# A change to a kernel

A Trainium2 kernel in raw Bass. Each change is traced through the code before it is run; then its result is given, and at the end why.

## The inputs

From the reference program:

~~~python
D_MODEL = 1024
BATCH = 1
SEQ = 256
DEPTH = 1
SSD_INNER = 2 * D_MODEL
SSD_HEAD_DIM = 64
SSD_HEADS = SSD_INNER // SSD_HEAD_DIM
SSD_GROUPS = 8
SSD_HEADS_PER_GROUP = SSD_HEADS // SSD_GROUPS
SSD_STATE = 128
SSD_CONV = 4
SSD_CHUNK = 128
SSD_CONV_DIM = SSD_INNER + 2 * SSD_GROUPS * SSD_STATE
SC_WIDTH = D_MODEL
SC_KERNEL = 3
N_EXPERTS = 64
TOP_K = 8
N_EXPERT_GROUPS = 8
TOPK_EXPERT_GROUPS = 4
D_EXPERT = 256
ROUTED_SCALE = 2.5
MOE_BLOCK = 128
LN_EPS = 1e-5
RMS_EPS = 1e-5
ALPHA = (2.0 * DEPTH) ** 0.25
BETA = (8.0 * DEPTH) ** -0.25
_IN_SIZES = (SSD_INNER, SSD_CONV_DIM, SSD_HEADS, SC_WIDTH, SC_WIDTH, SC_WIDTH, D_MODEL, D_MODEL)
IN_COLS = int(sum(_IN_SIZES))
IN_SPLITS = [int(v) for v in np.cumsum(_IN_SIZES)[:-1]]
DEPTH_2 = 2
HEAD_DIM = 64
FOX_HEADS = 8
FOX_WIDTH = FOX_HEADS * HEAD_DIM
POOL_GROUPS = 4
POOL_WINDOWS = (2, 4, 8, 16)
POOL_WIDTH = D_MODEL - FOX_WIDTH
POOL_GROUP_DIM = POOL_WIDTH // POOL_GROUPS
Q_BLOCK = 128
DECAY_LORA = 64
def setup_inputs(seed=0):
    out = dict(first_inputs(seed))
    for name, value in second_inputs(seed + 1).items():
        if name != "x":
            out[name + "_2"] = value
    return out
def setup_inputs(seed=0):
    import zlib
    import numpy as np
    out = dict(_drawn_inputs(seed))
    spreads = {}
    factors = {'ssd_conv_b': 8.0,
     'ssd_D': 7.569,
     'ssd_norm_w': 2.861,
     'hy_q_gain_2': 4.024,
     'hy_k_gain_2': 4.089,
     'rw_k_k_2': 6.462,
     'rw_ln_b_2': 6.932}
    for name, (base, spread) in spreads.items():
        noise = np.random.default_rng([zlib.crc32(name.encode()), seed]).standard_normal(out[name].shape)
        drawn = base * np.exp(spread * noise) if base else spread * noise
        out[name] = __import__('jax').numpy.asarray(drawn.astype(out[name].dtype))
    for name, factor in factors.items():
        out[name] = (out[name] * factor).astype(out[name].dtype)
    return out
~~~

## The kernel

This version passes the check below. Parts that the changes do not touch are left out, as marked.

~~~python
from contextlib import ExitStack
import concourse.bass as bass
from concourse import mybir
F32 = mybir.dt.float32
F32R = mybir.dt.float32r
I32 = mybir.dt.int32
ALU = mybir.AluOpType
ACT = mybir.ActivationFunctionType
AX_X = mybir.AxisListType.X
P = 128
T = 256
NT = T // P
D = 1024
KC = D // P
INNER = 2 * D
HEADS = 32
GROUPS = 8
HPG = HEADS // GROUPS
HD = 64
STATE = 128
XBC = INNER + 2 * GROUPS * STATE
EXPERTS = 64
# ... lines 23 to 37 left out
TW = 2048
BANKS = 8
R_BUFS = (3, 14)
TILE_STAGES = [("ada1", 8), ("z", 8), ("xbc", 16), ("sc", 12), ("gates", 8), ("sc_out", 4), ("gate1a", 2), ("gate1b", 2),
               ("ssd_out", 8),
               ("w_o", 4), ("ada2", 8), ("gate2a", 2), ("moe", 3), ("gate2b", 2), ("hy_in", 10), ("hy_out", 4),
               ("ffn0", 3 * (D_FF // F_E)), ("rw_r", 4), ("rw_k", 4), ("rw_v", 4), ("rw_o", 4),
               ("ffn1", 3 * (D_FF // F_E))]
# ... lines 46 to 55 stand in the diff
        out[name] = at
        at += n
    out["end"] = at
# ... lines 59 to 64 left out
UNITS = starts(UNIT_STAGES)
# ... lines 66 to 74 left out
GROUP = 32
# ... lines 76 to 179 left out
def rk(kind, q, i=0):
    return RK[kind, q, i]
ROUTE = starts([("iota", P), ("row", 16), ("part", 1), ("base", EXPERTS)])
ROWS = P * STEPS
OVER_COL = STEPS - FIRST_STEP["mixed"]
# ... lines 185 to 192 left out
def build(nc, a, out, dbg=None):
    with ExitStack() as ctx:
# ... lines 195 to 198 left out
        arena = ctx.enter_context(nc.sbuf_tensor("arena", [P, 16 * TW], F32))
        arena_r = nc.alloc_sbuf_tensor_at("arena_r", [P, (R_BUFS[1] - R_BUFS[0]) * TW], F32R,
                                          offset=arena_at + R_BUFS[0] * TW * 4)
        last_r = nc.alloc_sbuf_tensor_at("last_r", [P, 2, TW], F32R, offset=arena_at + 14 * TW * 4)
        twin_at = (nc.sbuf_base + 31) // 32 * 32
        twin = ctx.enter_context(nc.sbuf_tensor("twin", [P, TW], F32))
        twin_r = nc.alloc_sbuf_tensor_at("twin_r", [P, TW], F32R, offset=twin_at)
        spare_at = (nc.sbuf_base + 31) // 32 * 32
        spare = ctx.enter_context(nc.sbuf_tensor("spare", [P, 2, TW], F32))
        high = nc.alloc_sbuf_tensor_at("high", [P, 2, TW], F32R, offset=spare_at)
        cst = ctx.enter_context(nc.sbuf_tensor("cst", [P, N_CONST], F32))
        small = ctx.enter_context(nc.sbuf_tensor("small", [P, 556], F32))
        ps = ctx.enter_context(nc.psum_tensor("ps", [P, BANKS, 512], F32))
        sems = {}
        def sem(name):
            if name not in sems:
                sems[name] = ctx.enter_context(nc.semaphore(name))
            return sems[name]
        def buf(i, n=1):
            return arena[:, i * TW:(i + n) * TW]
        def rbuf(i, n=1):
            return arena_r[:, (i - R_BUFS[0]) * TW:(i - R_BUFS[0] + n) * TW]
# ... lines 221 to 234 left out
        def sml(name, n, off=0):
            at = small_at[name] + off
            return small[:, at:at + n]
        gates = sml("G", 2 * (EXPERTS + 1))
        ident, le, gt, ones = const("ident"), const("le"), const("gt"), const("ones")
        def bank(stage, i):
            if stage == "moe":
                return BANKS - MOE_BANKS + i % MOE_BANKS
            return (UNITS[stage] + i) % BANKS
        def use(stage, i):
            if stage == "moe":
                return units_in_bank(UNITS["moe"], bank(stage, i)) + i // MOE_BANKS
            moe = len(MOE) // MOE_BANKS if UNITS[stage] >= UNITS["moe"] and bank(stage, i) >= BANKS - MOE_BANKS else 0
# ... lines 248 to 253 stand in the diff
        def filled(mm, stage, i):
            mm.then_inc(sem(f"ps_full{bank(stage, i)}"), 1)
        def full(eng, stage, i):
            eng.wait_ge(sem(f"ps_full{bank(stage, i)}"), use(stage, i) + 1)
        def parts_of(stage, u):
            return gate2_parts if stage == "gate2b" else ada_parts[:, u % 2, :]
        def read(ins, stage, i):
            ins.then_inc(sem(f"ps_read{bank(stage, i)}"), 1)
        def was_read(eng, stage, i):
            eng.wait_ge(sem(f"ps_read{bank(stage, i)}"), use(stage, i) + 1)
# ... lines 264 to 272 left out
        def loaded(pe, stage, i, rounds=0):
            pe.wait_ge(sem(f"w_loaded{slot(stage, i)}"), ((TILES[stage] + i) // SLOTS + 1 + rounds) * 16)
        def used(mm, stage, i):
            mm.then_inc(sem(f"w_used{slot(stage, i)}"), 1)
        def splits(stage, i, rounds=0):
# ... lines 278 to 284 left out
        class Steps:
            def __init__(self, eng, order):
                self.eng, self.order, self.counts = eng, order, {}
            def __call__(self, ins, name=None):
                name = name or self.order
                self.counts[name] = self.counts.get(name, 0) + 1
                ins.then_inc(sem(name), 1)
                self.eng.wait_ge(sem(name), self.counts[name])
            def read(self, ins, stage, i):
                ins.then_inc(sem(f"ps_read{bank(stage, i)}"), 1)
                self.eng.wait_ge(sem(f"ps_read{bank(stage, i)}"), use(stage, i) + 1)
# ... lines 296 to 302 left out
        h_tok = tok(buf(3))
# ... lines 304 to 317 left out
        b14, b15 = buf(14), buf(15)
# ... lines 319 to 339 left out
        rt_scores, biased, picked, gsel, part_no, unit = (pairs_of(b14[:, 128 * i:128 * (i + 1)]) for i in range(6))
# ... lines 341 to 390 left out
        hidT_hi, hidT_lo = (rbuf(5)[:, o:o + 512].rearrange("p (t n) -> p t n", t=NT) for o in (1024, 1536))
        hT_hi, hT_lo = feat(rbuf(4)), feat(rbuf(13))
        y_hi, y_lo = feat(rbuf(9, 2)), feat(rbuf(7, 2))
        scv_hi, scv_lo = feat(rbuf(5)), feat(rbuf(11))
# ... lines 395 to 401 stand in the diff
        v_tok, og = tok(buf(6)[:, 0:D]), tok(buf(6)[:, D:2 * D])
        u_tok = tok(buf(7)[:, 0:D])
# ... lines 404 to 427 left out
        u_rw, yv = tok(buf(7)), tok(b14)
# ... lines 429 to 438 left out
        def p2(name, n, off=0):
            return sml("p2", n, P2[name] + off)
# ... lines 441 to 445 left out
        def _(sp):
# ... lines 447 to 453 left out
            def expert_rows(dst, src, s, landed):
                u = weights_of(s)
                first = sp.value_load(w_at[0:1, u:u + 1], min_val=0, max_val=2 * EXPERTS * P - P)
                sp.dma_start(dst, src[bass.ds(first & (EXPERTS * P - P), P), :],
                             cond=first < EXPERTS * P).then_inc(sem(f"{landed}{s % SETS}"), 16)
            def gate_up(s):
                expert_rows(gu_w[s % SETS], a["moe_gu"], s, "gu_in")
# ... lines 461 to 505 left out
            if dbg:
                for i, (name, ap) in enumerate(dbg):
                    src = {"arena": arena[:], "small": small[:]}[name]
                    sp.dma_start(ap, src).then_inc(sem("dbg"), 16)
                    sp.wait_ge(sem("dbg"), 16 * (i + 1))
        @block.gpsimd
        def _(pool):
# ... lines 513 to 520 left out
            pool.dma_start(b15[:, 616:1128], a["router_w"]).then_inc(sem("params1_in"), 16)
            row(rows1, a["rows1"]).then_inc(sem("params1_in"), 16)
            pool.dma_start(sml("p2", 100), a["p2_params"]).then_inc(sem("params1_in"), 16)
            pool.dma_start(route, a["route"]).then_inc(sem("params1_in"), 16)
            def rest_of_tiles(stage, n, first=0):
                for i in range(first, n):
                    s = slot(stage, i)
                    pool.wait_ge(sem(f"w_hi{s}"), splits(stage, i))
                    pool.tensor_tensor(ring_lo[:, s, :], ring[:, s, :], hi_of(stage, i).bitcast(F32),
                                       ALU.subtract).then_inc(sem(f"w_split{s}"), 1)
# ... lines 531 to 588 left out
            pool.dma_start(b15[:, 768:1024], a["f_w"]).then_inc(sem("hy_params_in"), 16)
            row(b15[:, 64:200], a["rows2"]).then_inc(sem("hy_params_in"), 16)
            pool.dma_start(b15[:, 256:768], a["pool_w"]).then_inc(sem("hy_params_in"), 16)
            pool.dma_start(b14, a["bands"]).then_inc(sem("hy_params_in"), 16)
            all_read(pool, "hy_out", 4)
            pool.dma_start(buf(0, 2)[:, 0:KC * 288], a["lora1"]).then_inc(sem("lora_in"), 16)
            pool.dma_start(buf(1)[:, 512:512 + D], a["lora2"]).then_inc(sem("lora_in"), 16)
            pool.dma_start(b14[:, D:2 * D], a["g2"][0:P, :]).then_inc(sem("lora_in"), 16)
            pool.dma_start(b15[0:32, D:2 * D], a["g2"][P:160, :]).then_inc(sem("lora_in"), 16)
            row(b15[:, 0:D], a["rw_kk_ka"][:, 0:D]).then_inc(sem("kk_in"), 16)
# ... lines 599 to 618 left out
            all_read(pool, "g2", 4)
            pool_step(pool.tensor_tensor(heads(buf(11)), heads(buf(10)), spread(sml("dec", 32), HD), ALU.mult))
            pool_step(pool.tensor_tensor(heads(buf(11)), heads(buf(11)), spread(v_mean, HD), ALU.add))
# ... lines 622 to 629 stand in the diff
            def carry(mm):
                if late:
                    mm.then_inc(sem(late.pop(0)), 1)
                return mm
# ... lines 634 to 636 left out
            def busy_in(stage, unit, count):
                claim(pe, stage, unit)
                busy(pb(stage, unit), count)
            def used_late(stage, i):
                late.append(f"w_used{slot(stage, i)}")
            def split(stage, i, rounds=0):
                pe.wait_ge(sem(f"w_split{slot(stage, i)}"), splits(stage, i, rounds))
            def three(dst, lhs, stage, tile, cols, start, stop):
                hi, lo = lhs
                w, rest = hi_of(stage, tile)[:, cols], ring_lo[:, slot(stage, tile), cols]
                head = pe.matmul(dst, hi, w, start=start, stop=False, skip_group_check=True)
                pe.matmul(dst, hi, rest, start=False, stop=False, skip_group_check=True)
                return head, pe.matmul(dst, lo, w, start=False, stop=stop, skip_group_check=True)
            def product_tok(stage, lhs, unit, tile, ready=None, quarter_ready=None, by_quarter=None):
                for t in range(NT):
                    claim(pe, stage, unit + t)
                for half in range(2):
                    if ready:
                        ready(half)
                    if half or not by_quarter:
                        split(stage, tile + half)
                    for t in range(NT):
                        for k in range(4 * half, 4 * half + 4):
                            if by_quarter and t == half == 0:
                                by_quarter(k)
                            if quarter_ready and t == k % 2 == 0:
                                quarter_ready(k // 2)
                            head, mm = three(pb(stage, unit + t), [part[:, k, tokens(t)] for part in lhs], stage,
                                             tile + half, slice((k % 4) * 512, (k % 4 + 1) * 512),
                                             k == 0, k == KC - 1)
                            if k == 4 * half and t == 0:
                                carry(head)
                        if half:
                            filled(mm, stage, unit + t)
# ... lines 671 to 676 stand in the diff
                hi, lo = parts
                count = hi.shape[1]
                for k in range(count):
                    if ready:
                        ready(k)
                    w, rest = hi_of(stage, tile)[:, cols(k)], ring_lo[:, slot(stage, tile), cols(k)]
                    head = pe.matmul(dst, w, hi[:, k, :], start=(k == 0), stop=False)
# ... lines 684 to 717 left out
            def turn(stage, unit, blocks):
                claim(pe, stage, unit)
                for n, src in enumerate(blocks):
                    mm = pe.transpose(pb(stage, unit)[0:src.shape[1], n * P:n * P + src.shape[0]], src, ident)
                    if n == 0 and len(blocks) > 1:
                        carry(mm)
                filled(mm, stage, unit)
# ... lines 725 to 727 left out
            def turn_tile(stage, t, src=h_tok):
                for i in range(4):
                    if t == 0:
                        claim(pe, stage, i)
                    for c in range(2):
                        mm = pe.transpose(pb(stage, i)[:, (2 * c + t) * P:(2 * c + t + 1) * P],
                                          src[:, t, (2 * i + c) * P:(2 * i + c + 1) * P], ident)
                        if t == c == 0:
# ... lines 736 to 741 stand in the diff
            def tokens(t):
                return slice(t * P, (t + 1) * P)
            def experts(stage):
                before, count = EXPERTS_BEFORE[stage], EXPERTS_OF[stage]
# ... lines 746 to 754 stand in the diff
                        head, mm = three(ps[:, 5 - t, :], (hT_hi[:, k, tokens(t)], hT_lo[:, k, tokens(t)]),
                                         stage, tile, slice((k % 4) * 512, (k % 4 + 1) * 512), k == 0, k == KC - 1)
                        if k == 0:
                            carry(head)
                        if t == NT - 1 and k == 3:
                            used(mm, stage, tile)
                    mm.then_inc(sem(f"gu_full{t}"), 1)
                    if t == NT - 1:
                        used_late(stage, tile)
# ... lines 764 to 772 left out
                def down(e, tile, rounds, t, first, last):
# ... lines 774 to 776 left out
                    for f in range(2):
                        for half in range(2):
                            fs = slice(f * P, (f + 1) * P)
                            head, mm = three(ps[:, 2 * t + half, :], (hidT_hi[:, t, fs], hidT_lo[:, t, fs]), stage, tile,
                                             slice(f * D + half * 512, f * D + half * 512 + 512),
                                             first and f == 0, last and f == 1)
                            if f == 0 and half == 0:
                                carry(head)
                    mm.then_inc(sem(f"down_done{t}"), 1)
                    if t == NT - 1:
# ... lines 787 to 808 stand in the diff
                    banks_read((2, 3, 6, 7))
                    busy(ps[:, 3, :], 1)
# ... lines 811 to 830 left out
            def shared_half(t, half):
                if t == 0:
                    split("moe", half)
                for k in range(4 * half, 4 * half + 4):
                    head, mm = three(ps[:, 5 - t, :], (hT_hi[:, k, tokens(t)], hT_lo[:, k, tokens(t)]), "moe", half,
# ... lines 836 to 881 left out
            def routed():
# ... lines 883 to 894 left out
                def gate_up(i):
                    claim(pe, "moe", mu("gu", i))
                    for s in units_of(i):
                        pe.wait_ge(sem(f"gu_in{s % SETS}"), 16 * (s // SETS + 1))
                    for k in range(KC):
                        if k % 4 == 0:
                            was_read(pe, "moe", mu("x", i, k // 4))
                        for h, (s, at) in enumerate(groups_of(i)):
                            mm = pe.matmul(pb("moe", mu("gu", i))[at, :], x_cols[:, k, at],
                                           gu_w[s % SETS][:, k * 512:(k + 1) * 512], start=(k == 0),
                                           stop=(k == KC - 1), skip_group_check=True)
                            if k == h == 0:
                                carry(mm)
                    filled(mm, "moe", mu("gu", i))
# ... lines 909 to 1010 left out
            def four_chunks(stage):
                def ready(half):
                    was_read(pe, stage, 2 * half)
                    was_read(pe, stage, 2 * half + 1)
                return ready
# ... lines 1016 to 1105 left out
            stack("router", router_w, EXPERTS, (h2_whole,),
                  ready=lambda k: was_read(pe, "h2T", k // 2))
            busy_in("router", 1, 2)
            stack_sums("router", const("sum2", EXPERTS), EXPERTS)
            pe.wait_ge(sem("h_lo"), KC + 4)
# ... lines 1111 to 1131 left out
            stack("f", b15[:, 768:1024].rearrange("p (k m) -> p k m", m=HEADS), HEADS, (hT_hi, hT_lo),
                  ready=lambda k: pe.wait_ge(sem("a0_lo"), k + 1))
            for u in range(5):
# ... lines 1135 to 1137 left out
                if u == 3:
                    pe.wait_ge(sem("qk_ready"), 1)
                    for i in range(4):
                        src = (q_tok, k_tok)[i // 2]
# ... lines 1142 to 1188 left out
            turn_all("attT", att_tok, 4)
            busy_in("hy_out", 0, 2)
            def half_of_catT(half):
                if half:
# ... lines 1193 to 1206 stand in the diff
            pe.wait_ge(sem("scaled"), 7)
            turn_tile("r0T", 0)
            busy_in("rw_r", 0, 1)
            pe.wait_ge(sem("r0_ready"), 1)
            turn_tile("r0T", 1)
# ... lines 1212 to 1217 left out
            for u in range(2):
                product_tok("rw_k", wide_parts("rw_k"), 2 * u, 2 * u,
                            ready=lambda half: pe.wait_ge(sem("variant_lo"), half + 5))
# ... lines 1221 to 1246 left out
            for u in range(2):
                product_tok("rw_v", wide_parts("rw_v"), 2 * u, 2 * u,
                            ready=lambda half: pe.wait_ge(sem("variant_lo"), half + 7))
# ... lines 1250 to 1419 left out
            for q in (2, 3):
                solved(q)
# ... lines 1422 to 1442 stand in the diff
            act.dma_start(cst[:], a["consts"]).then_inc(sem("const_in"), 16)
            step = Steps(act, "act_order")
# ... lines 1445 to 1450 left out
            def scaled_feat(stage, dst, gain, first, end):
                for i in range(first, end):
                    full(act, stage, i)
                    for c in range(2):
                        ins = fn(dst[:, 2 * i + c, :], pb(stage, i)[:, c * T:(c + 1) * T], ACT.Copy,
                                 scale=gain[:, 2 * i + c:2 * i + c + 1])
                        step(ins) if c == 0 else step.read(ins, stage, i)
# ... lines 1458 to 1464 stand in the diff
                for i in ((0, 1, 2) if u < 0 else (2 * u + 3, 2 * u + 4)):
                    if i < n:
                        round_tile(stage, i)
            def round_tiles(stage, *tiles):
                for i in tiles:
                    round_tile(stage, i)
            def hT_parts(stage, gain=None):
                for i in range(4):
                    full(act, stage, i)
                    if gain is None:
                        fn(rbuf(4)[:, i * 512:(i + 1) * 512], pb(stage, i), ACT.Copy).then_inc(sem("hT_hi"), 1)
                    else:
# ... lines 1477 to 1482 stand in the diff
            def root(n, off=0):
                roots[0] += 1
                act.wait_ge(sem("root_asked"), roots[0])
                step(fn(sml("rs", n, off), sml("sq", n, off), ACT.Sqrt), "root_done")
            scales = [0]
            def centred_rows(t):
                scales[0] += 1
                act.wait_ge(sem("scale_ready"), scales[0])
                fn(x[:, t, :], x[:, t, :], ACT.Identity, bias=sml("ms", 1, t),
                   scale=sml("rs", 1, t)).then_inc(sem("scaled"), 1)
            def scaled_rows(shifted=False):
                scales[0] += 1
                act.wait_ge(sem("scale_ready"), scales[0])
                if shifted:
                    ins = fn(h_tok[:, 0, :], x[:, 0, :], ACT.Identity, bias=sml("ms", 1), scale=sml("rs", 1))
                else:
                    ins = fn(h_tok[:, 0, :], x[:, 0, :], ACT.Copy, scale=sml("rs", 1))
                ins.then_inc(sem("scaled"), 1)
# ... lines 1501 to 1508 left out
            def warm(func):
                step(fn(sml("warm", 1), sml("one", 1), func))
            def experts(stage):
# ... lines 1512 to 1515 left out
                def hidden(e, t, warm=True):
# ... lines 1517 to 1519 left out
                    fn(hidT_hi[:, t, :], ps[:, 6 + t, 0:T], ACT.Copy).then_inc(sem(f"hidT_hi{t}"), 1)
# ... lines 1521 to 1549 left out
            def routed():
# ... lines 1551 to 1556 left out
                def y_rounded(i):
                    if i >= 2:
                        act.wait_ge(sem("combined"), i - 1)
                    for n in range(2):
                        full(act, "moe", mu("y", i, n))
                        fn(y_high[:, i % 2, n * 512:(n + 1) * 512], pb("moe", mu("y", i, n)),
                           ACT.Copy).then_inc(sem("y_high"), 1)
# ... lines 1564 to 1568 left out
                    fn(sg_s[:, i % 2, :], pb("moe", mu("gu", i))[:, 0:F_E], ACT.Silu).then_inc(sem("sg_s"), 1)
# ... lines 1570 to 1590 left out
            def h1_rounded(half):
                for c in range(4 * half, 4 * half + 4):
# ... lines 1593 to 1596 left out
                    fn(hT_hi[:, c, :], h1_whole[:, c, :], ACT.Copy).then_inc(sem("hT_hi"), 1)
# ... lines 1598 to 1691 left out
            for i in range(8):
                full(act, "yT", i)
                for c in range(2):
                    fn(y_hi[:, 2 * i + c, :], pb("yT", i)[:, c * T:(c + 1) * T], ACT.Copy,
                       scale=sp_param("norm_w", 16)[:, 2 * i + c:2 * i + c + 1]).then_inc(sem("y_hi"), 1)
            for j in (1, 2):
                round_tile("ssd_out", j, turn=True)
            for j in range(8):
                act.wait_ge(sem("merged"), j + 1)
                fn(hT_hi[:, j, :], ga[:, j, :], ACT.Copy).then_inc(sem("hi_w_o"), 1)
# ... lines 1702 to 1718 left out
            round_tile("moe", 0)
# ... lines 1720 to 1722 left out
            for i in range(4):
                was_read(act, "h2T", i)
                fn(rbuf(4)[:, i * 512:(i + 1) * 512], buf(10)[:, i * 512:(i + 1) * 512],
                   ACT.Copy).then_inc(sem("hT_hi"), 1)
# ... lines 1727 to 1732 left out
            round_tile("moe", 1)
            modulated(act, "ada2", 1)
            act.dma_start(h2_rows.rearrange("(t p) n -> p t n", p=P), h_tok).then_inc(sem("h2_stored"), 16)
            round_tile("moe", 2)
# ... lines 1737 to 1743 left out
            for c in range(KC):
# ... lines 1745 to 1748 left out
                fn(hT_hi[:, c, :], a0_whole[:, c, :], ACT.Copy).then_inc(sem("hT_hi"), 1)
# ... lines 1750 to 1755 left out
            for i in range(10):
# ... lines 1757 to 1768 left out
                    round_tile("hy_out", 0)
                    act.wait_ge(sem(f"w_used{slot('hy_in', 8)}"), (TILES["hy_in"] + 8) // SLOTS + 1)
                    round_tile("hy_out", 1)
                act.wait_ge(sem("hy_scale"), i % 2 + 1)
                full(act, "hy_in", i)
                step.read(fn(hy[i // 2][:, i % 2, :], pb("hy_in", i), ACT.Sigmoid if i // 2 == 3 else ACT.Copy,
                             scale=sml("hs", 1, i % 2)), "hy_in", i)
# ... lines 1776 to 1801 left out
            fn(rbuf(4)[:, 0:D], buf(13)[:, 0:D], ACT.Copy).then_inc(sem("hi_catT"), 1)
            for i in range(2):
                full(act, "attT", i)
                fn(rbuf(4)[:, D + i * 512:D + (i + 1) * 512], pb("attT", i), ACT.Copy).then_inc(sem("hi_catT"), 1)
            round_tiles("hy_out", 2, 3)
# ... lines 1807 to 1814 stand in the diff
            root(1, 1)
            round_tile("rw_r", 2)
            def round_quarter(q):
                act.wait_ge(sem("variant"), q + 1)
                at = slice(q * 512, (q + 1) * 512)
                fn(rbuf(11)[:, at], buf(6)[:, at], ACT.Copy).then_inc(sem("variant_hi"), 1)
# ... lines 1821 to 1825 left out
            def round_halves(stage, src, first):
                for half in range(2):
                    act.wait_ge(sem("variant"), first + half)
                    at = slice(half * D, (half + 1) * D)
                    fn(wide_hi[stage][:, at], src[:, at], ACT.Copy).then_inc(sem("variant_hi"), 1)
# ... lines 1831 to 1912 left out
                solved(q)
            level(2, 1)
# ... lines 1915 to 1921 stand in the diff
            for q in (2, 3):
                level(q, 4)
            root(16)
            for q in (2, 3):
# ... lines 1926 to 1941 stand in the diff
            step = Steps(dve, "dve_order")
            ts, tt, stt = dve.tensor_scalar, dve.tensor_tensor, dve.scalar_tensor_tensor
            M, A, S = ALU.mult, ALU.add, ALU.subtract
# ... lines 1945 to 1951 left out
            def half_moments(src, t, half):
                step(dve.bn_stats(sml("st", 6, 12 * t + 6 * half), src[:, t, half * 512:(half + 1) * 512]))
                if half:
                    step(dve.bn_aggr(sml("mv", 2, 2 * t), sml("st", 12, 12 * t)))
# ... lines 1956 to 1969 left out
            def ask_rms(t):
                step(stt(out=sml("ms", 1, t), in0=mv[:, t, 0:1], scalar=mv[:, t, 0:1], in1=mv[:, t, 1:2], op0=M, op1=A))
                step(ts(sml("sq", 1, t), sml("ms", 1, t), RMS_EPS_2, None, A), "root_asked")
# ... lines 1973 to 1976 left out
            def rms_of_first():
                roots[0] += 1
                dve.wait_ge(sem("root_done"), roots[0])
                step(dve.reciprocal(sml("rs", 1), sml("rs", 1)), "scale_ready")
            def rms_of_second(name):
                ask_rms(1)
                inverse_root(1, 1)
                step(ts(h_tok[:, 1, :], x[:, 1, :], sml("rs", 1, 1), None, M), name)
# ... lines 1985 to 2013 left out
            def rest_of_tile(stage, i, rounds=0):
                s = slot(stage, i)
                dve.wait_ge(sem(f"w_hi{s}"), splits(stage, i, rounds))
                tt(ring_lo[:, s, :], ring[:, s, :], hi_of(stage, i).bitcast(F32), S).then_inc(sem(f"w_split{s}"), 1)
            def rest_ahead(stage, u, n):
                for i in ((0, 1, 2) if u < 0 else (2 * u + 3, 2 * u + 4)):
                    if i < n:
                        rest_of_tile(stage, i)
            def rest_of_tiles(stage, *tiles):
                for i in tiles:
                    rest_of_tile(stage, i)
            hT_hi_seen = [0]
            def hT_parts(stage, gain=None, lo=13):
                for i in range(4):
                    chunks = 1 if gain is None else 2
                    hT_hi_seen[0] += chunks
                    dve.wait_ge(sem("hT_hi"), hT_hi_seen[0])
                    for c in range(chunks):
                        if gain is None:
                            at = slice(i * 512, (i + 1) * 512)
                            step.read(tt(rbuf(lo)[:, at], pb(stage, i), rbuf(4)[:, at].bitcast(F32), S), stage, i)
                        else:
                            j = 2 * i + c
# ... lines 2037 to 2042 stand in the diff
                step(tt(tmp, tmp, dst, A))
                step(tt(dst, dst, e, M))
                step(dve.reciprocal(tmp, tmp))
# ... lines 2046 to 2085 left out
                rest_of_tile("moe", 2)
# ... lines 2087 to 2099 left out
            def experts(stage):
# ... lines 2101 to 2105 left out
                def hidden(e, t):
                    dve.wait_ge(sem(f"hidT_hi{t}"), before + e + 1)
                    tt(hidT_lo[:, t, :], ps[:, 6 + t, 0:T], hidT_hi[:, t, :].bitcast(F32), S).then_inc(sem(f"hidT{t}"), 1)
# ... lines 2109 to 2138 left out
            step(dve.tensor_copy(c_cols, spread(sml("sq", 8), 32)), "c_cols")
# ... lines 2140 to 2147 left out
            def h1_sums(half):
                for c in range(4 * half, 4 * half + 4):
# ... lines 2150 to 2155 left out
                    else:
                        ins.then_inc(sem("h1_whole"), 1)
            def h1_rest(half):
                for c in range(4 * half, 4 * half + 4):
                    hT_hi_seen[0] += 1
                    dve.wait_ge(sem("hT_hi"), hT_hi_seen[0])
                    tt(h1_lo[:, c, :], h1_whole[:, c, :], hT_hi[:, c, :].bitcast(F32), S).then_inc(sem("h_lo"), 1)
# ... lines 2163 to 2311 left out
                dve.wait_ge(sem("hT_hi"), hT_hi_seen[0])
                was_read(dve, "h2T", i)
                tt(rbuf(13)[:, at], buf(10)[:, at], rbuf(4)[:, at].bitcast(F32), S).then_inc(sem("h_lo"), 1)
            rest_of_tile("moe", 0)
# ... lines 2316 to 2347 left out
            rest_of_tile("moe", 1)
# ... lines 2349 to 2395 left out
                read(dve.tensor_copy(x_cols[:, 4:8, :], pb("moe", mu("x", i, 1)).rearrange(
                    "p (k n) -> p k n", n=P)), "moe", mu("x", i, 1))
# ... lines 2398 to 2447 left out
            def a0_sum(i):
                full(dve, "a0T", i)
                for c in range(2 * i, 2 * i + 2):
# ... lines 2451 to 2454 left out
                    else:
                        ins.then_inc(sem("a0_whole"), 1)
            def a0_rest(i):
                for c in range(2 * i, 2 * i + 2):
                    hT_hi_seen[0] += 1
                    dve.wait_ge(sem("hT_hi"), hT_hi_seen[0])
                    tt(hT_lo[:, c, :], a0_whole[:, c, :], hT_hi[:, c, :].bitcast(F32), S).then_inc(sem("a0_lo"), 1)
# ... lines 2462 to 2491 left out
            step(dve.tensor_reduce(sml("sq", 32), heads(buf(12)), AX_X, A))
# ... lines 2493 to 2506 left out
            rest_of_tiles("hy_out", 0, 1)
            def row_max(h):
# ... lines 2509 to 2511 left out
                src = pb("att", 3 * h)[:, 0:3 * P].rearrange("p (b n) -> p b n", n=P)
# ... lines 2513 to 2516 left out
            def attend(h):
# ... lines 2518 to 2520 left out
                for t in range(NT):
                    ins = stt(out=att_tok[:, t, cols], in0=pb("att", 3 * h + 2)[:, t * HD:(t + 1) * HD],
# ... lines 2523 to 2533 left out
            step(tt(rbuf(13)[:, 0:D], buf(13)[:, 0:D], rbuf(4)[:, 0:D].bitcast(F32), S), "lo_catT")
            for i in range(2):
                at = slice(D + i * 512, D + (i + 1) * 512)
                dve.wait_ge(sem("hi_catT"), i + 2)
# ... lines 2538 to 2554 stand in the diff
                    cols, t = slice(i % 2 * 512, i % 2 * 512 + 512), i // 2
                    if i % 2 == 0:
# ... lines 2557 to 2584 left out
            def rest_of_halves(stage, src, first):
                for half in range(2):
                    dve.wait_ge(sem("variant_hi"), first + half)
# ... lines 2588 to 2613 left out
            step(dve.tensor_reduce(sml("sq", 32), heads(buf(12)), AX_X, A))
# ... lines 2615 to 2657 left out
                full(dve, "kT", i)
                step.read(dve.tensor_copy(buf(12)[:, i * 512:(i + 1) * 512], pb("kT", i)), "kT", i)
            eye = const("eye", CH)
            def tile_heads(ap, t):
                return heads(tok(ap)[:, t, :])
            def tile_squares(t):
                step(tt(tile_heads(b15, t), tile_heads(b14, t), tile_heads(b14, t), M))
            def tile_spread(t):
                step(dve.tensor_reduce(sml("sq", 16, 16 * t), tile_heads(b15, t), AX_X, A))
                step(ts(sml("sq", 16, 16 * t), sml("sq", 16, 16 * t), 1.0 / HD, GN_EPS, M, A), "root_asked")
            def tile_out(t, first, count, name=None):
                at = slice(first * HD, (first + count) * HD)
                y = yv[:, t, at]
                step(tt(heads(y), heads(y), spread(sml("rs", count, 16 * t + first), HD), M))
                step(tt(y, y, g_tok[:, t, at], M))
                step(tt(y, y, tok(buf(11))[:, t, at], A), name)
# ... lines 2674 to 2742 left out
            level(3, 4)
            tile_spread(0)
            level(2, 5)
# ... lines 2746 to 2776 stand in the diff
    same = j // CH == s // CH
    f = np.float32
# ... lines 2779 to 2803 left out
    at = [0]
# ... lines 2805 to 2864 left out
        for unit, col in {"solo": ((0, 0),), "mixed": ((0, 0), (1, 2 * GROUP)), "narrow": ((0, 0), (1, GROUP))}[ORDER[i]]:
# ... lines 2866 to 2920 left out
~~~

## The check

Each version is built for the chip and then run in the instruction-level simulator with its race detector on. The run must end, and the outputs must be finite and agree with the reference within bounds. A version can fail by a data race, a semaphore race, a deadlock, NaN or inf, wrong values, a read of memory that it has not written, or a refusal by the build. The simulator fills memory that was never written with NaN and refuses most reads of bytes that still belong to an earlier tile.

## Change 1, to the kernel above

~~~diff
--- before.py
+++ after.py
@@ -46,10 +46,10 @@
 UNIT_STAGES = [("ada1", 8), ("h1T", 4), ("z", 8), ("dt", 3), ("xbc", 32), ("sc", 24), ("dec", 2), ("gates", 16), ("xsT", 8),
                ("BT", 2), ("ssd", 64), ("gate1a", 2), ("sc_out", 8), ("gate1b", 2), ("yT", 8), ("ssd_out", 8), ("w_o", 4),
                ("ada2", 8), ("gate2a", 2), ("h2T", 4), ("router", 3), ("gate2b", 2), ("moe", 0), ("a0T", 4), ("f", 3), ("hy_in", 10), ("qkT", 4),
-               ("att", 24), ("pool", 4), ("mix", 4), ("attT", 2), ("hy_out", 4), ("f0T", 4), ("r0T", 4),
+               ("att", 24), ("pool", 4), ("mix", 4), ("attT", 2), ("hy_out", 4), ("f0T", 8), ("r0T", 4),
                ("rw_r", 4), ("rw_k", 4), ("lw", 1), ("la", 1), ("w2", 4), ("a2", 4), ("lg", 2), ("L", 4), ("PC", 1),
                ("rw_v", 4), ("g2", 4), ("artT", 8), ("bT", 4), ("kT", 4), ("rk", 117),
-               ("yoT", 4), ("rw_o", 4), ("f1T", 4)]
+               ("yoT", 4), ("rw_o", 4), ("f1T", 8)]
 def starts(stages):
     at, out = 0, {}
     for name, n in stages:
@@ -248,6 +248,8 @@
             return (UNITS[stage] + i) // BANKS + moe
         def pb(stage, i):
             return ps[:, bank(stage, i), :]
+        def pair_unit(stage, t, n):
+            return ((1, 2, 3, 0) if t else (5, 4, 6, 7))[n] - UNITS[stage] & BANKS - 1
         def claim(pe, stage, i):
             if use(stage, i):
                 pe.wait_ge(sem(f"ps_read{bank(stage, i)}"), use(stage, i))
@@ -395,7 +397,12 @@
         h1_lo = feat(rbuf(3))
         w_hi = [rbuf(i) for i in (9, 10, 11, 12, 7, 8)]
         high3 = [high[:, 0, :], high[:, 1, :], twin_r[:, :]]
+        own_hi = {"hy_out": [high[:, 1, :], twin_r[:, :], high[:, 0, :], rbuf(7)],
+                  "rw_o": [twin_r[:, :], last_r[:, 1, :], high[:, 1, :], rbuf(6)]}
+        yo0_hi, yo0_lo = (rbuf(12)[:, o:o + D].rearrange("p (c t) -> p c t", t=P) for o in (0, D))
         def hi_of(stage, i):
+            if stage in own_hi:
+                return own_hi[stage][i]
             return w_hi[slot(stage, i)] if stage in ("ffn0", "ffn1") else high3[(TILES[stage] + i) % 3]
         a0_whole = feat(buf(10))
         q_tok, k_tok = tok(buf(5)[:, 0:D]), tok(buf(5)[:, D:2 * D])
@@ -622,8 +629,7 @@
             pool_step(pool.tensor_tensor(tok(buf(11)), tok(buf(11)), rows(buf(12)[:, D:2 * D], NT), ALU.add))
             pool_step(pool.tensor_tensor(tok(buf(11)), tok(buf(11)), g_tok, ALU.mult))
             pool_step(pool.tensor_tensor(g_tok, g_tok, rows(buf(12)[:, 0:D], NT), ALU.mult), "y_parts")
-            rest_of_tiles("rw_o", 1)
-            rest_of_tiles("rw_o", 3, 2)
+            rest_of_tiles("rw_o", 4)
         @block.tensor
         def _(pe):
             late = []
@@ -671,6 +677,23 @@
                     if not half:
                         used(mm, stage, tile)
                 used_late(stage, tile + 1)
+            def half_of_unit(stage, lhs, t, u, half, ready=None):
+                if half == 0:
+                    claim(pe, stage, 2 * u + t)
+                if ready:
+                    ready(half)
+                split(stage, 2 * u + half)
+                for k in range(4 * half, 4 * half + 4):
+                    head, mm = three(pb(stage, 2 * u + t), lhs(t, k), stage, 2 * u + half,
+                                     slice((k % 4) * 512, (k % 4 + 1) * 512), k == 0, k == KC - 1)
+                    if k == 4 * half:
+                        carry(head)
+                if half:
+                    filled(mm, stage, 2 * u + t)
+                    if t:
+                        used_late(stage, 2 * u + half)
+                elif t:
+                    used(mm, stage, 2 * u)
             def feat_sum(stage, unit, tile, parts, cols, ready=None):
                 claim(pe, stage, unit)
                 dst = pb(stage, unit)[:, 0:T]
@@ -736,6 +759,11 @@
                             carry(mm)
                     if t == 1:
                         filled(mm, stage, i)
+            def turn_rows_of(stage, t, src, i):
+                turn(stage, 2 * (1 - t) + i, [src[:, t, (4 * i + c) * P:(4 * i + c + 1) * P] for c in range(4)])
+            def turn_pairs(stage, t):
+                for n in range(4):
+                    turn(stage, pair_unit(stage, t, n), [h_tok[:, t, c * P:(c + 1) * P] for c in (2 * n, 2 * n + 1)])
             def turn_half(stage, half):
                 for i in range(2 * half, 2 * half + 2):
                     turn(stage, i, [h_tok[:, t, (2 * i + c) * P:(2 * i + c + 1) * P] for c in range(2) for t in range(NT)])
@@ -746,9 +774,14 @@
                 def gate_up(e, j, rounds, t, warm, turned=None):
                     if warm:
                         pe.wait_ge(sem(f"hid{t}"), before + e)
+                    if turned:
+                        banks_read((5 - t,))
                     for k in range(KC):
+                        if turned and t == 0 and k == 6:
+                            pe.wait_ge(sem(SECOND[stage]), 1)
+                            turn_pairs(turned, 1)
                         if turned and k % 2 == 0:
-                            was_read(pe, turned, k // 2)
+                            was_read(pe, turned, pair_unit(turned, t, k // 2))
                         tile = gate_up_tile(j, k // 4)
                         if t == 0 and k % 4 == 0:
                             split(stage, tile, rounds)
@@ -787,22 +820,24 @@
                         used_late(stage, tile)
                 def step(e, j, rounds=0, first=False, second=False):
                     warm = not first or before > 0
-                    gate_up(e, j, rounds, 0, warm, turned=first and TURNED[stage])
+                    turned = TURNED[stage] if first else None
+                    gate_up(e, j, rounds, 0, warm, turned)
                     if not first:
                         turn_hidden(e - 1, 1, warm)
                         down(e - 1, down_tile(j - 1), rounds, 0, second, False)
-                    gate_up(e, j, rounds, 1, warm)
+                    gate_up(e, j, rounds, 1, warm, turned)
+                    if first:
+                        banks_read((0, 1, 2, 3, 6, 7))
                     turn_hidden(e, 0, warm)
                     if not first:
                         down(e - 1, down_tile(j - 1), rounds, 1, second, False)
                 TURNED = {"ffn0": "f0T", "ffn1": "f1T"}
+                SECOND = {"ffn0": "f0_ready", "ffn1": "f1_ready"}
                 def banks_read(banks=range(BANKS)):
                     units = UNITS[TURNED.get(stage, "moe")]
                     for b in banks:
                         moe = len(MOE) // MOE_BANKS if stage != "moe" and b >= BANKS - MOE_BANKS else 0
                         pe.wait_ge(sem(f"ps_read{b}"), units_in_bank(units, b) + moe)
-                if stage != "moe":
-                    banks_read()
                 if stage == "moe":
                     pe.wait_ge(sem("marks"), 4)
                     sum_bases()
@@ -1193,14 +1228,13 @@
                     all_read(pe, "attT", 2)
                 else:
                     pe.wait_ge(sem("lo_catT"), 1)
-            for u in range(2):
-                product_tok("hy_out", (hT_hi, hT_lo), 2 * u, 2 * u, ready=half_of_catT)
-            busy_in("f0T", 0, 2)
+            def cat_of(t, k):
+                return hT_hi[:, k, tokens(t)], hT_lo[:, k, tokens(t)]
+            for t, u, half in ((0, 0, 0), (1, 0, 0), (0, 0, 1), (0, 1, 0), (0, 1, 1), (1, 0, 1), (1, 1, 0)):
+                half_of_unit("hy_out", cat_of, t, u, half, half_of_catT)
             pe.wait_ge(sem("scaled"), 6)
-            turn_tile("f0T", 0)
-            busy_in("r0T", 0, 1)
-            pe.wait_ge(sem("f0_ready"), 1)
-            turn_tile("f0T", 1)
+            turn_pairs("f0T", 0)
+            half_of_unit("hy_out", cat_of, 1, 1, 1)
             experts("ffn0")
             busy(ps[:, 5, :], 3)
             pe.wait_ge(sem("acc_read"), 4)
@@ -1422,21 +1456,26 @@
             for q in (2, 3):
                 chunk_maps(q)
             chain(2)
+            pe.wait_ge(sem("rw_y"), 1)
+            for i in range(2):
+                turn_rows_of("yoT", 0, yv, i)
             carried_out(1)
-            busy_in("yoT", 0, 7)
-            for i in range(4):
-                if i == 2:
-                    busy_in("rw_o", 0, 1)
-                if i % 2 == 0:
-                    pe.wait_ge(sem("rw_y"), i // 2 + 1)
-                turn("yoT", i, [yv[:, t, (2 * i + c) * P:(2 * i + c + 1) * P] for c in range(2) for t in range(NT)])
-            for u in range(2):
-                product_tok("rw_o", (hT_hi, hT_lo), 2 * u, 2 * u, ready=four_chunks("yoT"))
-            busy_in("f1T", 0, 2)
+            def yo_of(t, k):
+                return (hT_hi[:, k, tokens(1)], hT_lo[:, k, tokens(1)]) if t else (yo0_hi[:, k, :], yo0_lo[:, k, :])
+            def yo_ready(t):
+                return lambda half: was_read(pe, "yoT", 2 * (1 - t) + half)
+            for u, half in ((0, 0), (0, 1), (1, 0)):
+                half_of_unit("rw_o", yo_of, 0, u, half, yo_ready(0))
+            for i in range(2):
+                pe.wait_ge(sem("rw_y"), i + 2)
+                turn_rows_of("yoT", 1, yv, i)
+            half_of_unit("rw_o", yo_of, 0, 1, 1)
+            for half in range(2):
+                half_of_unit("rw_o", yo_of, 1, 0, half, yo_ready(1))
             pe.wait_ge(sem("scaled"), 8)
-            turn_tile("f1T", 0)
-            pe.wait_ge(sem("f1_ready"), 1)
-            turn_tile("f1T", 1)
+            turn_pairs("f1T", 0)
+            for half in range(2):
+                half_of_unit("rw_o", yo_of, 1, 1, half)
             experts("ffn1")
         @block.scalar
         def _(act):
@@ -1458,7 +1497,7 @@
             def round_tile(stage, i, rounds=0, turn=False):
                 loaded(act, stage, i, rounds)
                 s = slot(stage, i)
-                if turn or (stage not in ("ffn0", "ffn1", "moe") and i >= 3):
+                if turn or (stage not in ("ffn0", "ffn1", "moe", "hy_out", "rw_o") and i >= 3):
                     act.wait_ge(sem(f"w_used{slot(stage, i - 3)}"), (TILES[stage] + i - 3) // SLOTS + 1)
                 fn(hi_of(stage, i), ring[:, s, :], ACT.Copy).then_inc(sem(f"w_hi{s}"), 1)
             def round_ahead(stage, u, n):
@@ -1477,6 +1516,18 @@
                         for c in range(2):
                             fn(hT_hi[:, 2 * i + c, :], pb(stage, i)[:, c * T:(c + 1) * T], ACT.Copy,
                                scale=gain[:, 2 * i + c:2 * i + c + 1]).then_inc(sem("hT_hi"), 1)
+            def gained_hi(stage, t, gain):
+                for c in range(KC):
+                    unit = pair_unit(stage, t, c // 2)
+                    full(act, stage, unit)
+                    fn(hT_hi[:, c, t * P:(t + 1) * P], pb(stage, unit)[:, c % 2 * P:(c % 2 + 1) * P], ACT.Copy,
+                       scale=gain[:, c:c + 1]).then_inc(sem("hT_hi"), 1)
+            def yo_hi(t):
+                for i in range(2):
+                    unit = 2 * (1 - t) + i
+                    full(act, "yoT", unit)
+                    dst = hT_hi[:, 4 * i:4 * i + 4, P:T] if t else yo0_hi[:, 4 * i:4 * i + 4, :]
+                    fn(dst, pb("yoT", unit).rearrange("p (c t) -> p c t", t=P), ACT.Copy).then_inc(sem("hT_hi"), 1)
             def stacked_sums(stage):
                 full(act, stage, 0)
                 step.read(fn(stacked, pb(stage, 0)[:, 0:T], ACT.Copy), stage, 0)
@@ -1807,8 +1858,9 @@
             round_tiles("ffn0", 0, 1)
             root(1, 0)
             scaled_rows()
+            gained_hi("f0T", 0, p2("ffn_norm", 8))
             root(1, 1)
-            hT_parts("f0T", p2("ffn_norm", 8))
+            gained_hi("f0T", 1, p2("ffn_norm", 8))
             experts("ffn0")
             root(1, 0)
             scaled_rows()
@@ -1915,7 +1967,7 @@
             level(3, 1)
             level(2, 2)
             full(act, "rk", rk("yq", 1))
-            round_tile("rw_o", 0)
+            round_tiles("rw_o", 0, 1)
             level(3, 2)
             level(2, 3)
             level(3, 3)
@@ -1926,16 +1978,17 @@
                 solved(q)
             full(act, "rk", rk("yq", 2))
             round_tile("rw_o", 2)
+            full(act, "rk", rk("yq", 3))
+            round_tile("rw_o", 3)
+            yo_hi(0)
             root(16, 16)
-            hT_parts("yoT")
-            act.wait_ge(sem("rw_y"), 2)
-            round_tile("rw_o", 1)
-            round_ahead("rw_o", 0, 4)
+            yo_hi(1)
             round_tiles("ffn1", 0, 1)
             root(1, 0)
             scaled_rows()
+            gained_hi("f1T", 0, p2("ffn_norm", 8, 8))
             root(1, 1)
-            hT_parts("f1T", p2("ffn_norm", 8, 8))
+            gained_hi("f1T", 1, p2("ffn_norm", 8, 8))
             experts("ffn1")
         @block.vector
         def _(dve):
@@ -2037,6 +2090,25 @@
                             ins = stt(out=hT_lo[:, j, :], in0=pb(stage, i)[:, c * T:(c + 1) * T],
                                       scalar=gain[:, j:j + 1], in1=hT_hi[:, j, :].bitcast(F32), op0=M, op1=S)
                             step(ins) if c == 0 else step.read(ins, stage, i)
+            def gained_lo(stage, t, gain):
+                for c in range(KC):
+                    if c % 2 == 0:
+                        hT_hi_seen[0] += 2
+                        dve.wait_ge(sem("hT_hi"), hT_hi_seen[0])
+                    unit = pair_unit(stage, t, c // 2)
+                    at = slice(t * P, (t + 1) * P)
+                    ins = stt(out=hT_lo[:, c, at], in0=pb(stage, unit)[:, c % 2 * P:(c % 2 + 1) * P],
+                              scalar=gain[:, c:c + 1], in1=hT_hi[:, c, at].bitcast(F32), op0=M, op1=S)
+                    if c % 2:
+                        read(ins, stage, unit)
+            def yo_lo(t):
+                for i in range(2):
+                    unit = 2 * (1 - t) + i
+                    hT_hi_seen[0] += 1
+                    dve.wait_ge(sem("hT_hi"), hT_hi_seen[0])
+                    cs = slice(4 * i, 4 * i + 4)
+                    lo, hi = (hT_lo[:, cs, P:T], hT_hi[:, cs, P:T]) if t else (yo0_lo[:, cs, :], yo0_hi[:, cs, :])
+                    read(tt(lo, pb("yoT", unit).rearrange("p (c t) -> p c t", t=P), hi.bitcast(F32), S), "yoT", unit)
             def log1p_exp(e, ln, tmp, dst):
                 step(ts(tmp, e, 1.0, -1.0, A, A))
                 step(ts(dst, tmp, 0.0, None, ALU.is_equal))
@@ -2538,17 +2610,22 @@
                 step.read(tt(rbuf(13)[:, at], pb("attT", i), rbuf(4)[:, at].bitcast(F32), S), "attT", i)
             rest_of_tiles("hy_out", 2, 3)
             rest_of_tiles("ffn0", 0, 1)
-            for i in range(4):
-                cols, t = slice(i // 2 * 512, i // 2 * 512 + 512), i % 2
-                full(dve, "hy_out", i)
-                step.read(tt(x[:, t, cols], pb("hy_out", i), x[:, t, cols], A), "hy_out", i)
-                if i == 3:
-                    rms_of_first()
-                half_moments(x, t, i // 2)
-                if i == 2:
-                    ask_rms(0)
-            rms_of_second("f0_ready")
-            hT_parts("f0T", p2("ffn_norm", 8))
+            def added_half(stage, t, u):
+                cols, i = slice(u * 512, u * 512 + 512), 2 * u + t
+                full(dve, stage, i)
+                step.read(tt(x[:, t, cols], pb(stage, i), x[:, t, cols], A), stage, i)
+                half_moments(x, t, u)
+            def added_rows(stage, turned, gain, name):
+                added_half(stage, 0, 0)
+                added_half(stage, 0, 1)
+                ask_rms(0)
+                rms_of_first()
+                added_half(stage, 1, 0)
+                gained_lo(turned, 0, gain)
+                added_half(stage, 1, 1)
+                rms_of_second(name)
+                gained_lo(turned, 1, gain)
+            added_rows("hy_out", "f0T", p2("ffn_norm", 8), "f0_ready")
             def ffn(stage):
                 experts(stage)
                 for i in range(4):
@@ -2746,31 +2823,20 @@
             level(3, 5)
             inverse_root(16)
             dve.wait_ge(sem("y_parts"), 1)
-            tile_out(0, 0, 16)
+            tile_out(0, 0, 16, "rw_y")
             for q in (2, 3):
                 chunk_maps(q)
             chain(2)
+            yo_lo(0)
             carried_out(1)
             tile_squares(1)
             tile_spread(1)
             inverse_root(16, 16)
             for first in (0, 8):
                 tile_out(1, first, 8, "rw_y")
-            hT_parts("yoT")
-            rest_of_tile("rw_o", 1)
-            rest_ahead("rw_o", 0, 4)
+            yo_lo(1)
             rest_of_tiles("ffn1", 0, 1)
-            for i in range(4):
-                cols, t = slice(i // 2 * 512, i // 2 * 512 + 512), i % 2
-                full(dve, "rw_o", i)
-                step.read(tt(x[:, t, cols], pb("rw_o", i), x[:, t, cols], A), "rw_o", i)
-                if i == 3:
-                    rms_of_first()
-                half_moments(x, t, i // 2)
-                if i == 2:
-                    ask_rms(0)
-            rms_of_second("f1_ready")
-            hT_parts("f1T", p2("ffn_norm", 8, 8))
+            added_rows("rw_o", "f1T", p2("ffn_norm", 8, 8), "f1_ready")
             ffn("ffn1")
 def _consts(np):
     j, s = np.arange(P)[:, None], np.arange(P)[None, :]
~~~

### Trace

1. The hunks, in order.
 - UNIT_STAGES: f0T and f1T go from 4 to 8 units, so the banks of later stages shift.
 - `pair_unit` maps the pairs to fixed banks.
 - `own_hi` places rounded weights: hy_out in high1, twin, high0, rbuf(7); rw_o in twin, `last_r[:, 1, :]`, high1, rbuf(6). `yo0_hi`/`yo0_lo` take rbuf(12).
 - Pool: the rest of all four rw_o tiles.
 - PE: `half_of_unit`, `turn_rows_of`, `turn_pairs`; second-token transposes inside `gate_up`; `banks_read` split up; hy_out and rw_o reordered; yoT t=0 turned before `carried_out(1)`.
 - ACT: the `w_used` wait is dropped for hy_out and rw_o; `gained_hi`, `yo_hi`; rw_o tile 1 rounded beside tile 0, tile 3 after yq 3.
 - DVE: `gained_lo`, `yo_lo`, `added_rows`; rw_o rests removed; `tile_out(0, 0, 16, "rw_y")`.

2. Unit starts. Summing the list gives hy_out 277, f0T 281, r0T 289, rk 342, yoT 459, rw_o 463, f1T 467. Banks: hy_out 5,6,7,0; yoT 3,4,5,6; rw_o 7,0,1,2. In `pair_unit` the subtraction binds before `&`, so f0T t=0 takes units 4,3,5,6 (banks 5,4,6,7) and t=1 takes units 0,1,2,7 (banks 1,2,3,0). For f1T the units are 2,1,3,4 and 6,7,0,5. All eight are distinct in both stages.

3. hy_out on PE. The order is (0,0,0),(1,0,0),(0,0,1),(0,1,0),(0,1,1),(1,0,1),(1,1,0), then the t=0 transposes, then (1,1,1). Could `gained_hi("f0T", 0)` overwrite catT while PE still reads it? It writes columns 0:128 of `hT_hi`; the remaining half reads `tokens(1)`, columns 128:256. The t=0 reads precede the transposes in PE order, and the Trainium skill's TensorE page says matmuls complete in program order. Closed. For t=1, `turn_pairs` follows (1,1,1), so its readers' fills follow too.

4. Could `turn_pairs("f0T", 0)` deadlock on its claims? Bank 5 needs hy_out unit 0 read, bank 6 unit 1, bank 7 unit 2. DVE reads units 0 and 2, computes the scale, and reads unit 1 in `added_half(stage, 1, 0)`, before `gained_lo`. PE filled unit 1 in (1,0,1), earlier. DVE then needs unit 3, filled by (1,1,1), which waits on nothing from DVE's `gained_lo`. No cycle.

5. Bank reuse in `gate_up`. t=0 accumulates in bank 5, which held pair 0. At k=0 `was_read(pe, turned, pair_unit(turned, t, k // 2))` waits for exactly that bank. t=1 uses bank 4, pair 1, waited for at k=2 of t=0. Pairs 2 and 3, banks 6 and 7, are waited for at k=4 and k=6. The transposes at k=6 write 1,2,3,0, not the open bank 5, so they leave its accumulation bits alone. `turn_hidden` and `down` follow the t=1 waits, which cover 1,2,3,0. Closed.

6. Counts. `gained_hi` gives 8 `hT_hi` increments per t; `gained_lo` adds 2 for each of four pairs, total 8. `yo_hi` gives 2 per t, `yo_lo` adds 1 twice. rw_y becomes 1 after tile 0, then 2 and 3; PE waits 1, then `i + 2` = 2 and 3. These agree.

7. yoT t=0 before `carried_out(1)`: the claim on bank 5 needs rk unit 111 (453) read. Which units `carried_out(1)` owns is in left-out lines, so nothing is concluded.

8. hy_out tile 3 in rbuf(7): `u_tok` used its first half, and its last reader stands in left-out pooling lines; ACT rounds the tile after both `attT` units are full. No fault is visible.

9. rw_o tile 1 in `last_r[:, 1, :]`. `last_r` is `[P, 2, TW]` at `arena_at + 14 * TW * 4`, so index 0 is arena buffer 14 and index 1 is buffer 15, all 2048 columns. That is `b15`. Who else uses `b15` while the weights live there?
 - Write: ACT, `round_tiles("rw_o", 0, 1)` after `full(act, "rk", rk("yq", 1))`, before `level(3, 2)`.
 - Readers: Pool's `rest_of_tiles("rw_o", 4)` subtracts `hi_of` of tile 1; PE reads tile 1 in `half_of_unit` (0,0,1) and again in (1,0,1).
 - DVE: `tile_squares(t)` writes `tile_heads(b15, t)`, and `tile_spread(t)` reads it. For t=1 that is b15 columns 1024:2048.

10. Does an edge keep `tile_squares(1)` away from PE's reads? DVE's order is `chain(2)`, `yo_lo(0)`, `carried_out(1)`, `tile_squares(1)`, `tile_spread(1)`, `inverse_root(16, 16)`, two `tile_out(1, ...)` with rw_y 2 and 3, `yo_lo(1)`. PE's order is yoT t=0, `carried_out(1)`, then (0,0), (0,1), (1,0) for t=0, and only then `pe.wait_ge(sem("rw_y"), 2)`.
 PE's (0,1) half waits for `was_read(... "yoT", 3)`, incremented in `yo_lo(0)`, before the squares, and for `w_split`, incremented by Pool. Neither names the squares. In the other direction, the squares' printed code has no wait on PE's `w_used` of tile 1. So the DVE write of b15[1024:2048] and PE's read of the same columns (k=6 and 7 of tile 1) are unordered.

11. Could the weights be finished with by then? No: PE reads tile 1 again in (1,0,1), after rw_y 2 and 3, and those follow `tile_squares(1)`. On every schedule columns 1024:2048 hold squares of y at that use, not weights. So the overlap is both a race and wrong data.

12. The earlier side: DVE's `tile_spread(0)` reads b15[0:1024] after `level(3, 4)`, while ACT wrote weights there before its own `level(3, 2)`. `tile_squares(0)` stands in left-out lines, so its edge to ACT is not settled, but the same buffer is shared there too. Before the change tile 1 took `high3[(TILES + 1) % 3]`, outside the arena, and was rounded only after rw_y 2.

13. Remaining places: rbuf(12) for yo0 holds 1024 hi and 1024 lo columns, which fit. Pool reads `buf(12)` columns in its work before "y_parts", and DVE waits for y_parts before `tile_out(0, ...)`, whose rw_y precedes the yoT turn and the rbuf(12) writes. Closed. rbuf(6) for tile 3 has its last old readers in left-out lines.

14. Weighing. The bank and counter rework around f0T and f1T holds in the printed lines. The fault is buffer 15, shared by rounded rw_o tile 1 and the squares scratch. The values would be wrong as well, but the race detector runs during simulation and should meet the unordered accesses before any output is compared. The expected failure is a data race in SBUF.

Verdict before the run: it fails with a data race (chance of passing: 6 in 100).

### Result

The version failed with a data race.

~~~text
RaceCondition: Single-core race (core 0)
WRITE(arena) without proper synchronization with prior op READ(last_r_51) which is Pool instruction #155, but this WRITE is only synchronized with Pool instructions through #148.
Prior Instruction I-5919 :  PL TensorTensor wait:S[w_hi3]>=21 out=[dt.float32r@ring_lo_49_set+6144:[[12288, 128], [1, 2048]]] in=[dt.float32@ring_set+6144:[[12288, 128], [1, 2048]], dt.float32@last_r_51_set+2048:[[4096, 128], [1, 2048]]] op=AluOpType.subtract  update:S[w_split3]++1
Current Instruction I-21271 : DVE TensorTensor out=[dt.float32@arena_set+30720:[[32768, 128], [1, 1024]]] in=[dt.float32@arena_set+28672:[[32768, 128], [1, 1024]], dt.float32@arena_set+28672:[[32768, 128], [1, 1024]]] op=AluOpType.mult  update:S[dve_order]++1
~~~

## Trying a fix

Steps 9 and 12 found it. Columns 30720 on are b15[0:1024]: the write is `tile_squares(0)`; Pool #155 reads tile 1 from `last_r[:, 1, :]`. Tiles need places clear of squares. Tile 3, needed last, can take `high[:, 0, :]` after rw_y 3, as the old tile 1 did.

~~~diff
--- before.py
+++ after.py
@@ -399,5 +399,5 @@
         high3 = [high[:, 0, :], high[:, 1, :], twin_r[:, :]]
         own_hi = {"hy_out": [high[:, 1, :], twin_r[:, :], high[:, 0, :], rbuf(7)],
-                  "rw_o": [twin_r[:, :], last_r[:, 1, :], high[:, 1, :], rbuf(6)]}
+                  "rw_o": [twin_r[:, :], high[:, 1, :], rbuf(6), high[:, 0, :]]}
         yo0_hi, yo0_lo = (rbuf(12)[:, o:o + D].rearrange("p (c t) -> p c t", t=P) for o in (0, D))
         def hi_of(stage, i):
@@ -1968,5 +1968,5 @@
             level(2, 2)
             full(act, "rk", rk("yq", 1))
-            round_tiles("rw_o", 0, 1)
+            round_tile("rw_o", 0)
             level(3, 2)
             level(2, 3)
@@ -1978,10 +1978,12 @@
                 solved(q)
             full(act, "rk", rk("yq", 2))
+            round_tile("rw_o", 1)
+            full(act, "rk", rk("yq", 3))
             round_tile("rw_o", 2)
-            full(act, "rk", rk("yq", 3))
-            round_tile("rw_o", 3)
             yo_hi(0)
             root(16, 16)
             yo_hi(1)
+            act.wait_ge(sem("rw_y"), 3)
+            round_tile("rw_o", 3)
             round_tiles("ffn1", 0, 1)
             root(1, 0)
~~~

No rounded rw_o tile lies in buffer 15 any more. The gates stay: twin after yq 1, high 1 after yq 2, rbuf(6) after yq 3. Tile 3 waits for rw_y 3, and the PE work that `yo_hi(1)` needs uses only tiles 0 to 2, so no cycle forms. The risk is a hidden late reader of buffer 6, of buffer 12 under yo0, or of buffers 4 and 13. The change's reordering otherwise looks sound, so passing is likelier than not. Chance of passing: 72 in 100.

The patched version passed the check.

The check reports no race once tile 1 is out of buffer 15; the patched version was not run on a chip. It cures the fault and still gives each of the four rw_o tiles a place of its own, though tiles 1 to 3 have other places than in the change. It gives up rounding tile 1 beside tile 0, rounding tile 2 before the wait for yq 3, and rounding tile 3 before `yo_hi(0)`. "as the old tile 1 did" is loose on the count: the old code waited for rw_y 2, then the last one. No run tested a hunk alone. The last old readers of `rbuf(6)` stand in left-out lines.

## Why change 1 failed

The rule comes from the message: a write by one engine needs synchronization with another engine's prior read of the same bytes, and an alias at a fixed offset is the same bytes. Before the change rw_o tile 1 was rounded into `high3`, outside the arena, after the last rw_y, so `b15` was free for the squares.

A chip would be harmed (not run). The Trainium skill's architecture page calls unsynchronized access to the same memory a real hazard. Also, by the printed order, `tile_squares(1)` overwrites columns 1024:2048 before PE's second token tile reads those weights.

The trace in hindsight. The verdict before the run was right. Step 9 decided it by mapping `last_r[:, 1, :]` onto `b15`, and it listed Pool's subtraction among the readers.

The pair in step 10, `tile_squares(1)` against PE's matmuls, is not the one reported. The message names `tile_squares(0)` against Pool's read, so the sharing noted in step 12 is a fault too; the edge to ACT that step 12 left open is not named in the message. The overwrite derived in step 11 follows from the printed order but was not run alone. Steps 10 and 11 describe the same sharing of `b15`, and the patched version removes it as well.

Steps 7, 8, 12 and 13 each left something to left-out lines. The patched version passed with the parts in steps 7 and 8 and the `rbuf(12)` places of step 13 unchanged; it removed the sharing of step 12, and `rbuf(6)` now holds tile 2 in place of tile 3.

To carry over. When a change gives weights a new home through an alias at a fixed offset, convert the offset to the arena buffer number and list every scratch use of that buffer. Then check each scratch write against every engine that writes or reads the weights, the engine computing their remainder included, and each scratch read against the write of the weights.
